# Transformer layer: sliding-window, dilated and memory attention, output projection, feed-forward network

A Trainium2 kernel in Tile, and a series of changes to it. Each change is traced through the code, then its result is given.

The kernel projects the prompt, runs three kinds of attention, and then the output projection and feed-forward stages, with a separate stream for the sample tokens. Window blocks (the A stream) and dilated blocks from `b_blocks` pass one at a time through `Attn.step`, a software pipeline in which a block's transposes come three steps and its `pv` five steps after its scores. Results go through DRAM scratch such as `obs` and `cat`, which `load_b` reads back for `combine` and the projection. The scheduler `sl` issues copies and stores a set number of ticks later; `flush_t` issues pending copies at once, and `bank` calls it before handing out the PSUM tile `T`. Semaphores come from dependency tracking in issue order, so what the code must get right is the order in which instructions are issued.

## The inputs

The reference program's inputs, by name, type and shape:

~~~text
x_prompt: float32 [1, 2048, 1024]
x_sample: float32 [8, 8, 1024]
cache_swa_k: float32 [1, 8, 128, 2, 64]
cache_swa_v: float32 [1, 8, 128, 2, 64]
cache_dil_k: float32 [1, 8, 2048, 6, 64]
cache_dil_v: float32 [1, 8, 2048, 6, 64]
cache_mem_k: float32 [1, 8, 256, 4, 64]
cache_mem_v: float32 [1, 8, 256, 4, 64]
mem_prompt: float32 [1, 256, 1024]
g_pre_mix: float32 [1, 1024]
w_in: float32 [1, 1024, 2048]
sinks: float32 [1, 2, 3]
w_mem_kv: float32 [1, 1024, 512]
w_o: float32 [1, 1024, 1024]
g_post_mix: float32 [1, 1024]
g_pre_ffn: float32 [1, 1024]
w_gate: float32 [1, 1024, 2816]
w_up: float32 [1, 1024, 2816]
w_down: float32 [1, 2816, 1024]
g_post_ffn: float32 [1, 1024]
~~~

## The kernel

This version passes the check below. Parts that the changes do not touch are left out, as marked.

~~~python
import heapq
from contextlib import ExitStack
import numpy as np
import concourse.bass as bass
import concourse.tile as tile
from concourse import mybir
from concourse._compat import with_exitstack
from concourse.masks import make_identity
F32 = mybir.dt.float32
F32R = mybir.dt.float32r
BF16 = mybir.dt.bfloat16
AF = mybir.ActivationFunctionType
OP = mybir.AluOpType
AX = mybir.AxisListType
PSUM = bass.MemoryType.PSUM
DRAM = bass.MemoryType.DRAM
D, SEQ, NB, NS = 1024, 2048, 8, 8
NT = SEQ // 128
TOK = SEQ + NB * NS
KT = D // 128
FF = 2816
NF = FF // 128
EPS = 1e-6
BIG = 3.0e38
NEG = -1.0e30
PAT = (1, 4, 16)
NKA = 640
NKB = 1408
# ... lines 29 to 36 left out
def constants():
# ... lines 38 to 48 left out
    pos = np.concatenate([np.arange(SEQ), np.tile(8192 + np.arange(NS), NB)]).astype(np.float32)
# ... lines 50 to 67 left out
    return {"c_masks": masks, "c_cs": cs.reshape(TOK, 64), "c_sel6": np.tile(sel6, (2, 1)),
            "c_fold": np.tile(np.eye(48, dtype=np.float32), (2, 1)), "c_sel4": sel4, "c_sel2": sel2, "c_smask": sm}
@with_exitstack
def body(ctx, tc, a, o, upto=9, dbg=None):
# ... lines 72 to 74 left out
    cst = ctx.enter_context(tc.tile_pool(name="cst", bufs=1))
    dram = ctx.enter_context(tc.tile_pool(name="dram", bufs=1, space=DRAM))
    def scratch(name, shape, dt=F32):
        return dbg[name] if name in dbg else dram.tile(shape, dt, name=name)
# ... lines 79 to 88 left out
    uts = dram.tile([NT + 1, 128, 2, KT, 128], F32, name="uts")
    hts = dram.tile([128, KT, TOK], F32, name="hts")
    pdk, pdv = o["p_dil_k"], o["p_dil_v"]
    sdk, sdv = o["s_dil_k"], o["s_dil_v"]
    idn = cst.tile([128, 128], F32, name="idn")
    make_identity(nc, idn)
    mhalf = cst.tile([128, 1], F32, name="mhalf")
    nc.gpsimd.memset(mhalf, -0.5)
    cs = cst.tile([128, NT + 1, 2, 32], F32, name="cs")
    gpm = cst.tile([128, KT], F32, name="gpm")
    def xrows(t):
        return a["x_prompt"][t * 128:(t + 1) * 128, :] if t < NT else a["x_sample"]
    def rows(t):
        return 128 if t < NT else 64
    def rstd(pool, ss, m=128):
        v = pool.tile([128, 1], F32, name="rs_v", bufs=3)
        r = pool.tile([128, 1], F32, name="rs_r", bufs=3)
# ... lines 106 to 109 left out
        def __init__(self):
            self.now, self.due, self.n, self.pend, self.last_t = 0, [], 0, [], 0
        def defer(self, k, fn):
            self.n += 1
            heapq.heappush(self.due, (self.now + k, self.n, fn))
        def defer_t(self, steps):
            steps = list(steps)
            self.pend.append(steps)
            def one():
                if steps:
                    steps.pop(0)()
                    if steps:
                        self.defer(1, one)
            self.defer(1, one)
        def flush_t(self, keep=0):
            while len(self.pend) > keep:
                steps = self.pend.pop(0)
                while steps:
                    steps.pop(0)()
        def tick(self):
            self.now += 1
            while self.due and self.due[0][0] <= self.now:
                heapq.heappop(self.due)[2]()
        def flush(self):
            while self.due:
                self.tick()
# ... lines 136 to 143 left out
    def rotary(pool, ps, out, t, nh, m):
        w = nh * 64
        t1 = pool.tile([128, 384], F32, name="rt1", bufs=1)
        t2 = pool.tile([128, 384], F32, name="rt2", bufs=1)
# ... lines 148 to 152 left out
        dup = lambda v, s: v[:, :, s:s + 1, :].to_broadcast([m, nh, nd, 32])
        def mul(x, i):
            nc.vector.tensor_mul(x[:m, :w].rearrange("p (a b) -> p a b", b=32), z3, tb(i))
        def last():
            nc.gpsimd.tensor_sub(out[:, :, :, 0:32], dup(v1, 0), dup(v2, 1))
            nc.vector.tensor_add(out[:, :, :, 32:64], dup(v1, 1), dup(v2, 0))
        return [lambda: mul(t1, 0), lambda: mul(t2, 1), last]
    def bank(ps, bufs=2):
        sl.flush_t(bufs - 1)
        sl.last_t = sl.now
        return ps.tile([128, 4, 128], F32, name="T", bufs=bufs)
    def transpose_half(src, dst, m, ps, h):
# ... lines 165 to 175 left out
    class Attn:
        def __init__(self, sb, ps, d_t, d_pv, nS, share, masked):
            self.sb, self.d_t, self.d_pv, self.share, self.masked = sb, d_t, d_pv, share, masked
            self.S = [ps.tile([128, 256], F32, name=f"S{i}", bufs=1) for i in range(nS)]
            self.T = ps.tile([128, 256], F32, name="PT", bufs=1)
            self.q, self.n, self.ns = [], 0, 0
        def step(self, b):
            q = self.q
            q.append(b)
            n = len(q) - 1
            def at(d):
                return q[n - d] if n >= d else None
            bt, bv = at(self.d_t), at(self.d_pv)
            bm, be = (at(1), at(2)) if self.masked else (b, b)
            if bt is not None:
                self.transposes(bt)
            if bv is not None:
                self.pv(bv)
                q[n - self.d_pv] = None
            if b is not None:
                if b.get("pre"):
                    b["pre"]()
                self.scores(b)
            if bm is not None:
                self.maximum(bm)
            if be is not None:
                self.exponentials(be)
            if bt is not None:
                self.evacuate(bt)
            if bv is not None and bv["post"]:
                bv["post"]()
        def scores(self, b):
            b["S"] = ps = self.S[self.ns % len(self.S)][:, :b["nk"]]
            self.ns += 1
            ov = b["oview"](ps)
            nc.tensor.matmul(ov, b["q"], b["k1"], start=True, stop=False)
            nc.tensor.matmul(ov, b["q"], b["k2"], start=False, stop=True)
        def maximum(self, b):
            b["P"] = P = self.sb.tile([128, 256], F32, name="P", bufs=self.d_t + (not self.masked))[:, :b["nk"]]
            if self.masked:
                nc.vector.tensor_tensor_reduce(P, b["S"], b["mask"], -1.0, b["init"], OP.add, OP.min, b["nm"])
            else:
                nc.vector.tensor_reduce(b["nm"], b["S"], axis=AX.X, op=OP.max, negate=True)
        def exponentials(self, b):
            src, scale = (b["P"], -1.0) if self.masked else (b["S"], 1.0)
            nc.scalar.activation(b["P"], src, AF.Exp, bias=b["nm"], scale=scale)
        def transposes(self, b):
            nk = b["nk"]
            b["T"] = pt = self.T[:, :nk]
            for j in range(0, nk, 128):
                nc.tensor.transpose(pt[:, j:j + 128], b["P"][:, j:j + 128], idn)
            self.n += 1
            b["act"] = self.n % self.share[1] < self.share[0]
        def evacuate(self, b):
            PT = b["PT"] = self.sb.tile([128, 256], F32, name="PTs", bufs=self.d_pv - self.d_t + 1)[:, :b["nk"]]
# ... lines 231 to 234 left out
        def pv(self, b):
            out = b["out"]()
            nj = b["nk"] // 128
            for j in range(nj):
                nc.tensor.matmul(out, b["PT"][:, j * 128:(j + 1) * 128], b["v"][j], start=j == 0, stop=j == nj - 1)
    ident_view = lambda ap: ap
    def stack_q(pt, qt):
        return [lambda: nc.scalar.activation(qt, pt, AF.Copy, scale=0.125),
                lambda: nc.vector.scalar_tensor_tensor(qt[64:128], pt[64:128], 0.125, qt[64:128].bitcast(F32),
                                                       op0=OP.mult, op1=OP.subtract)]
    s1 = tc.alloc_tile_pool(name="s1", bufs=2)
    w1 = tc.alloc_tile_pool(name="w1", bufs=1)
    st0 = tc.alloc_tile_pool(name="st0", bufs=1, side="right")
    ps1 = tc.alloc_tile_pool(name="ps1", bufs=2, space=PSUM)
    W1h = w1.tile([128, KT, NKB], F32R, name="W1h")
    W1l = w1.tile([128, KT, NKB], F32R, name="W1l")
    XT, UT, ZX = {}, {}, {}
    def load_x(t, pool=s1):
        x = XT[t] = pool.tile([128, D], F32, name="x", bufs=2 if pool is s1 else 1)
# ... lines 254 to 256 left out
    GB = [(640, 384, 0), (1024, 384, 384), (1408, 384, 768), (1792, 256, 1152)]
    def prep_norm(t, junk=None):
        x, m = XT[t], rows(t)
        if t not in UT and junk is None:
            UT[t] = s1.tile([128, 2, KT, 128], F32R, name="uT", bufs=2)
        junk = UT[t][:, 0].rearrange("p k m -> p (k m)") if junk is None else junk
        ss = s1.tile([128, 1], F32, name="ss", bufs=3)
# ... lines 264 to 266 left out
    def prep_T(t, h):
        if t not in UT:
            UT[t] = s1.tile([128, 2, KT, 128], F32R, name="uT", bufs=2)
# ... lines 270 to 273 left out
    def group1(t, g):
        c0, n, h0 = GB[g]
        m, ut = rows(t), UT[t]
        z = ps1.tile([128, 512], F32, name="z", bufs=3)[:m, :n]
# ... lines 278 to 293 left out
        if g < 2:
            zr = s1.tile([128, 384], F32, name="zr", bufs=2)
# ... lines 296 to 299 left out
        elif g == 2:
            zr = s1.tile([128, 384], F32, name="zr", bufs=2)
            sl.defer(1, lambda: nc.scalar.activation(zr[:m, :n], z, AF.Copy))
            sl.defer(3, lambda: store(zr))
        else:
            zr = ZX[t] = s1.tile([128, 4, 2, 64], F32, name="zx", bufs=4)
# ... lines 306 to 309 left out
    KKx = s1.tile([128, 4, 256], F32R, name="KKx", bufs=1)
    KLx = s1.tile([128, 4, 256], F32R, name="KLx", bufs=1)
    MV = s1.tile([128, 2, 4, 66], F32, name="MV", bufs=1)
# ... lines 313 to 315 left out
    def mem_kv():
        raw = {}
        def ld(i):
            raw[i] = s1.tile([128, 256], F32, name="wraw", bufs=3)
            k, c = i // 2, 256 * (i % 2)
            nc.sync.dma_start(raw[i], w_mem_v[:, k, c:c + 256])
        def ldx(i):
            x = s1.tile([128, D], F32, name="xm", bufs=1)
# ... lines 324 to 329 left out
        Wmh = wap.tile([128, KT, NKA], F32R, name="wah")
        Wml = wap.tile([128, KT, NKA], F32R, name="wal")
# ... lines 332 to 338 left out
        for i in range(2):
            mt = s1.tile([128, 2, KT, 128], F32R, name="um", bufs=1)
# ... lines 341 to 346 left out
            z = ps1.tile([128, 512], F32, name="z", bufs=3)
# ... lines 348 to 353 left out
            mk = s1.tile([128, 4, 2, 64], F32, name="mk", bufs=1)
            mv = s1.tile([128, 384], F32, name="zr", bufs=2)
# ... lines 356 to 370 left out
    def x_blocks(t):
# ... lines 372 to 375 left out
        qt = s1.tile([128, 4, 128], F32R, name="qxT", bufs=2)
        sl.defer_t(stack_q(pt, qt))
        ob = {}
        nm = s1.tile([128, 4], F32, name="nmx", bufs=2)
        def blk(h):
            def out():
                if h == 0:
                    ob["O"] = ps1.tile([128, 4, 66], F32, name="O", bufs=1)
                return ob["O"][:, h, :]
            def post():
                O = ob["O"]
                r = s1.tile([128, 4, 1], F32, name="rx", bufs=2)
                nc.vector.reciprocal(r, O[:, :, 64:65])
                ox = s1.tile([128, 4, 64], F32, name="ox", bufs=1)
                nc.vector.tensor_mul(ox, O[:, :, 0:64], r.to_broadcast([128, 4, 64]))
                sl.defer(2, lambda: nc.sync.dma_start(cat[t * 128:(t + 1) * 128, 768:1024], ox.rearrange("p h e -> p (h e)")))
            return dict(nk=256, oview=ident_view, q=qt[:, h, :], k1=KKx[:, h, :], k2=KLx[:, h, :],
                        nm=nm[:, h:h + 1],
                        v=[MV[:, i, h, :] for i in range(2)], out=out, post=post if h == 3 else None, pre=sl.flush_t if h == 0 else None)
# ... lines 395 to 398 left out
    def load_w(g, kk):
        c0, n, h0 = GB[g]
        raw = RAW0[g, kk] = st0.tile([128, 2, 384], F32, name=f"raw{g % 2}{kk}", bufs=1)
# ... lines 402 to 409 left out
    for g in range(2):
        for kk in range(0, KT, 2):
            load_w(g, kk)
        if g == 0:
# ... lines 414 to 417 left out
            UT[2] = st0.tile([128, 2, KT, 128], F32R, name="uT")
# ... lines 419 to 430 left out
    for g in range(4):
        for t in range(3):
            i = 0
            for _ in group1(t, g):
# ... lines 435 to 441 left out
                if g == 2 and t == 2 and i == 6:
                    prep_norm(3, st0.tile([128, 2, 384], F32, name="raw00", bufs=1).rearrange("p a b -> p (a b)").bitcast(BF16)[:, :D])
# ... lines 444 to 453 left out
    wap = tc.alloc_tile_pool(name="wA", bufs=1, side="right")
    WA, rawA = {}, {}
    def load_A(i):
        k, c = i // 3, 256 * (i % 3)
        n = min(256, NKA - c)
        rawA[i] = s1.tile([128, 256], F32, name="wraw", bufs=3)
        nc.sync.dma_start(rawA[i][:, :n], w_in_v[:, k, c:c + n])
    def split_A(i):
# ... lines 462 to 464 left out
        if i == 0:
            WA["h"] = wap.tile([128, KT, NKA], F32R, name="wah")
            WA["l"] = wap.tile([128, KT, NKA], F32R, name="wal")
        split_w(rawA.pop(i)[:, :n], WA["h"][:, k, c], WA["l"][:, k, c], gpm[:, k:k + 1])
    UA = {}
    def load_uT(t, pool):
        m = rows(t)
        UA[t] = pool.tile([128, 2, KT, 128], F32R, name="uT", bufs=2)
# ... lines 473 to 511 left out
    s2a = tc.alloc_tile_pool(name="s2a", bufs=2, side="right", reuse_waits="tile")
    KKa = s2a.tile([128, 2, 4, 128], F32R, name="KKa", bufs=1)
    KLa = s2a.tile([128, 2, 4, 128], F32R, name="KLa", bufs=1)
    VA = s2a.tile([128, 4, 2, 66], F32, name="VA", bufs=1)
    PZ = dict(ps=ps1, z=ps1, nz=3, nT=2)
    Aq = []
    def a_dense(t, g, ZT):
        m, slot, ut = rows(t), t % 4, UA[t]
        z = PZ["z"].tile([128, 512], F32, name="z", bufs=PZ["nz"])
# ... lines 521 to 525 left out
        if g == 0:
            ZT[t] = s2a.tile([128, 8, 2, 64], F32, name="za")
# ... lines 528 to 534 left out
        else:
            vt = s2a.tile([64, 2, 64], F32, name="vs", bufs=1)
        sl.defer(1, lambda: nc.scalar.activation(vt[:m], zv, AF.Copy))
        for i, f in enumerate(rotary(s2a, z[:m, :192], za[:m, 5:8], t, 3, m)):
            sl.defer(1 + i, f)
        def last():
# ... lines 541 to 551 left out
    QA = {}
    def a_transposes(t, i, ZT):
# ... lines 554 to 557 left out
        if i == 0:
            QA[t] = s2a.tile([128, 6, 128], F32R, name="qa")
            sl.defer_t(stack_q(pt, QA[t][:, 0:4]))
            sl.last_t += 1
            return
        q = stack_q(pt[:, 0:2], QA[t][:, 4:6])
        def k_hi():
            nc.scalar.activation(KKa[:, :, slot, :], pt[:, 2:4], AF.Copy)
        def k_lo():
            nc.vector.tensor_sub(KLa[:, :, slot, :], pt[:, 2:4], KKa[:, :, slot, :].bitcast(F32))
        sl.defer_t([q[0], k_hi, q[1], k_lo])
        sl.last_t += 3
        sl.defer(4, lambda: Aq.extend(a_blocks(t, QA.pop(t))))
    def a_gen():
        ZT = {}
        for t in range(NT + 1):
            for g in range(2):
                n = 0
                for _ in a_dense(t, g, ZT):
                    yield 1
                    n += 1
                    if t and n == 6:
                        while len(Aq) > 6 or sl.now < sl.last_t + 3:
                            yield 0
                        a_transposes(t - 1, g, ZT)
            if t + 2 <= NT:
                load_uT(t + 2, s2a)
    def a_blocks(t, qa):
        slot = t % 4
        nm = s2a.tile([128, 6], F32, name="nma", bufs=3)
        ob = {}
        def blk(h):
            kv = h // 3
            if t == 0:
                nk, ks, mask, vs = 128, slice(0, 1), masks[:, 128:256], [0]
            elif slot:
                nk, ks, mask, vs = 256, slice(slot - 1, slot + 1), masks[:, 0:256], [slot - 1, slot]
            else:
                nk, ks, mask, vs = 256, slice(0, 4, 3), masks[:, 128:384], [0, 3]
            def out():
                if h == 0:
                    ob["O"] = ps2.tile([128, 6, 66], F32, name="OA", bufs=1)
                return ob["O"][:, h, :]
            def post():
                O = ob["O"]
                e = s2a.tile([128, 6, 1], F32, name="ea", bufs=2)
                nc.vector.tensor_sub(e, nm[:, :, None], nsink[:, :, None])
                nc.scalar.activation(e, e, AF.Exp)
                nc.vector.tensor_add(e, O[:, :, 64:65], e)
                nc.vector.reciprocal(e, e)
                oa = s2a.tile([128, 6, 64], F32, name="oa", bufs=2)
                nc.vector.tensor_mul(oa, O[:, :, 0:64], e.to_broadcast([128, 6, 64]))
                sl.defer(1, lambda: nc.sync.dma_start(cat[t * 128:(t + 1) * 128, 0:384], oa.rearrange("p h e -> p (h e)")))
            return dict(nk=nk, oview=lambda x: x.rearrange("p (u j) -> p u j", j=128), q=qa[:, h, :],
                        k1=KKa[:, kv, ks, :], k2=KLa[:, kv, ks, :], mask=mask, init=nsink[:, h:h + 1], nm=nm[:, h:h + 1],
                        v=[VA[:, i, kv, :] for i in vs], out=out, post=post if h == 5 else None,
                        pre=sl.flush_t if h == 0 else None)
        return [blk(h) for h in range(6)]
    BH = {}
    def b_prep(h):
        st = BH[h] = {}
        c = slice(h * 64, h * 64 + 64)
        qv = qscr[:SEQ].rearrange("(t p) c -> p t c", p=128)
        kv = pdk.rearrange("(p t) c -> p t c", t=16)
        loaded = {}
        def load(what, i):
            n = loaded[what, i] = BP[0].tile([128, 8, 2, 64], F32, name="nat", bufs=3)
            src = (qv if what == "q" else kv)[:, 8 * i:8 * i + 8, c]
            for d in range(2):
                nc.sync.dma_start(n[:, :, d, :], src)
        def run(n):
            what, i = "kq"[n // 4], n % 4
            if n == 0:
                for nm in "QKL":
                    st[nm] = BP[h % 2].tile([128, 16, 128], F32R, name="B" + nm)
            s4 = slice(4 * i, 4 * i + 4)
            nat = loaded[what, i // 2]
            pt = bank(PZ["ps"], PZ["nT"])
            for j in range(4):
                nc.tensor.transpose(pt[:, j, :], nat[:, 4 * (i % 2) + j].rearrange("p d e -> p (d e)"), idn)
            if what == "q":
                sl.defer_t(stack_q(pt, st["Q"][:, s4]))
            else:
                sl.defer_t([lambda: nc.scalar.activation(st["K"][:, s4], pt, AF.Copy),
                            lambda: nc.vector.tensor_sub(st["L"][:, s4], pt, st["K"][:, s4].bitcast(F32))])
            if n == 1:
                load("q", 1)
        def loads():
            load("k", 0)
            load("k", 1)
            load("q", 0)
        return [loads] + [lambda n=n: run(n) for n in range(8)]
    def load_V(p, r):
        c = slice(p * 128, p * 128 + 128)
        dst = VB[r][:, :, 1:129]
        if r == 16:
            nc.sync.dma_start(dst, pdv.rearrange("(j c) e -> j c e", c=16)[:, :, c])
            return
        if r == 4:
            v = pdv.rearrange("(b j a c) e -> c b a j e", b=4, j=32, a=4, c=4)
        else:
            v = pdv.rearrange("(b j c) e -> b c j e", b=16, j=8, c=16)[None]
        for i in range(16):
            nc.sync.dma_start(dst[:, i, :], v[i // v.shape[1], i % v.shape[1], :, :, c])
    bn = [0]
    def b_blocks(h):
        st = BH[h]
        even = h % 2 == 0
        Q = st["Q"].rearrange("p t j -> p (t j)")
        os_ = {}
        def blk(pi, r, i):
# ... lines 669 to 680 left out
            def oview(x):
# ... lines 682 to 686 left out
                return x.rearrange("p (u a j) -> p u a j", u=2, j=n)
            nk = 128 if b == 0 else 256
            mask = masks[:, 128:256] if r == 16 else masks[:, mc + 256 - nk:mc + 256]
            vs = [i] if nk == 128 else [i - 1, i]
            e = i % 8
            if e == 0:
                os_["t"] = s2.tile([128, 8, 66], F32, name="OS", bufs=3)
            OS = os_["t"]
            n = bn[0]
            bn[0] += 1
            def store():
                u = i // 8
                if r == 16:
                    dst = obs[pi].rearrange("(i c) h e -> i c h e", c=16)[:, 8 * u:8 * u + 8, h, :]
                    nc.sync.dma_start(dst, OS)
                elif r == 4:
                    dst = obs[pi].rearrange("(b i c) h e -> i c b h e", b=4, c=4)[:, 2 * u:2 * u + 2, :, h, :]
                    for q in range(2):
                        nc.sync.dma_start(dst[:, q], OS[:, 4 * q:4 * q + 4])
                else:
                    dst = obs[pi].rearrange("(b i) h e -> i b h e", i=128)[:, 8 * u:8 * u + 8, h, :]
                    nc.sync.dma_start(dst, OS)
            def post():
                if n % 4 == 3:
                    nc.scalar.activation(OS[:, e - 3:e + 1, 0:65], OB[:, :, 0:65], AF.Copy)
                if e == 7:
                    sl.defer(1, store)
                if i == 15 and h in (1, 3):
                    load_V(h // 2 + 1, r)
            return dict(nk=nk, oview=oview, q=Q[:, qs], k1=keys(st["K"]), k2=keys(st["L"]),
                        mask=mask, init=BIG, nm=OS[:, e, 65:66],
                        v=[VB[r][:, x, 0:65] if even else VB[r][:, x, 65:130] for x in vs],
                        out=lambda: OB[:, n % 4, 0:65], post=post, pre=sl.flush_t if i == 0 else None)
        for pi, r in enumerate(PAT):
            for i in range(16):
                yield blk(pi, r, i)
    WO, R = {}, {}
    def bcast(pool, name, src, m=128):
        g = pool.tile([128, D], F32, name=name, bufs=1)
        nc.sync.dma_start(g[:m], bass.AP(tensor=src.tensor, offset=src.offset, ap=[[0, m], [1, D]]))
        return g
    CT, BST, CTT, X3, HN = {}, {}, {}, {}, {}
    def load_a(t):
        c, r0 = R["s"].tile([128, 512], F32, name="ca", bufs=3), t * 128
# ... lines 731 to 733 left out
    def load_b(t):
        r0 = t * 128
        b = BST[t] = R["s"].tile([128, 3, 6, 66], F32, name="bst", bufs=2)
        nc.sync.dma_start(b.rearrange("p a h e -> p a (h e)"), obs[:, r0:r0 + 128].rearrange("a p h e -> p a (h e)"))
        c = CT[t, 1] = R["s"].tile([128, 512], F32, name="cb", bufs=2)
        nc.sync.dma_start(c[:, :128], cat[r0:r0 + 128, 896:])
    def load_x3(t):
        X3[t] = R["n"].tile([128, D], F32, name="x3")
        nc.sync.dma_start(X3[t], xrows(t))
    def combine(t):
        b, ct = BST.pop(t), CT[t, 1]
        nt = R["s"].tile([128, 6], F32, name="c_nt", bufs=2)
        w = R["s"].tile([128, 3, 6], F32, name="c_w", bufs=2)
        l = R["s"].tile([128, 3, 6], F32, name="c_l", bufs=2)
        den = R["s"].tile([128, 6], F32, name="c_d", bufs=2)
        nm = b[:, :, :, 65]
        def s0():
            nc.vector.tensor_tensor(nt, nm[:, 0], nm[:, 1], op=OP.min)
            nc.vector.tensor_tensor(nt, nt, nm[:, 2], op=OP.min)
            nc.vector.tensor_sub(w, nt[:, None, :].to_broadcast([128, 3, 6]), nm)
            nc.scalar.activation(w, w, AF.Exp)
        def s1():
            nc.vector.tensor_mul(l[:, :, 0::2], w[:, :, 0::2], b[:, :, 0::2, 0])
            nc.vector.tensor_mul(l[:, :, 1::2], w[:, :, 1::2], b[:, :, 1::2, 64])
            nc.vector.tensor_add(den, l[:, 0], l[:, 1])
            nc.vector.tensor_add(den, den, l[:, 2])
            nc.vector.reciprocal(den, den)
            nc.vector.tensor_mul(w, w, den[:, None, :].to_broadcast([128, 3, 6]))
        def ov(par):
            return b[:, :, par::2, 1:65] if par == 0 else b[:, :, par::2, 0:64]
        def mul(par, eng):
            wv = w[:, :, par::2, None].to_broadcast([128, 3, 3, 64])
            eng.tensor_mul(ov(par), ov(par), wv)
        def add(par):
            cv = ct[:, 128:].rearrange("p (h e) -> p h e", e=64)[:, par::2]
            nc.vector.tensor_add(cv, ov(par)[:, 0], ov(par)[:, 1])
            nc.vector.tensor_add(cv, cv, ov(par)[:, 2])
        return [s0, s1, lambda: mul(0, nc.gpsimd), lambda: mul(1, nc.vector), lambda: add(1), lambda: add(0)]
    def split_T(src, dst, m, pt):
        for j in range(4):
            nc.tensor.transpose(pt[:, j, :m], src[:m, j * 128:(j + 1) * 128], idn[:m, :m])
        return [lambda: nc.scalar.activation(dst[:, 0, :, :m], pt[:, :, :m], AF.Copy),
                lambda: nc.vector.tensor_sub(dst[:, 1, :, :m], pt[:, :, :m], dst[:, 0, :, :m].bitcast(F32))]
    def cat_T(t, i):
        CTT[t, i] = R["s"].tile([128, 2, 4, 128], F32R, name=f"ctT{i}", bufs=2)
        pt = bank(PZ["ps"], PZ["nT"])
        sl.defer_t(split_T(CT.pop((t, i)), CTT[t, i], 128, pt))
# ... lines 781 to 786 left out
    def h_T(t, h):
        if h == 0:
            HT3[t] = R["n"].tile([128, KT, 128], F32, name="hT3")
# ... lines 790 to 793 left out
    def norms(t, m, pool, mix, ss, x, gpo, gpre, d):
        x1 = pool.tile([128, D], F32, name="x1")
        h = pool.tile([128, D], F32, name="hn")
        HN[t] = h
        rr = {}
        def sq(hf):
            junk = pool.tile([128, D], BF16, name="junk3")
# ... lines 801 to 804 left out
        def stt(hf):
            c = slice(512 * hf, 512 * hf + 512)
            nc.vector.scalar_tensor_tensor(x1[:m, c], mix[hf][:m], rr[0][:m], gpo[:m, c], op0=OP.mult, op1=OP.mult)
        def add(hf):
            c = slice(512 * hf, 512 * hf + 512)
            nc.gpsimd.tensor_add(x1[:m, c], x1[:m, c], x()[:m, c])
        def sq2():
            junk = pool.tile([128, D], BF16, name="junk3")
# ... lines 813 to 823 left out
    MIX = {}
    def outproj(t, i):
        ctT = CTT.pop((t, i))
        if i == 0:
            pool, tag, nb = (psz, "z", 2) if t % 3 == 0 and t < NT - 1 else (PZ["ps"], "mix", 4)
            MIX[t] = [pool.tile([128, 512], F32, name=tag, bufs=nb) for _ in range(2)]
        mix = MIX[t]
        for hf in range(2):
            c = slice(512 * hf, 512 * hf + 512)
            for j in range(4):
                if i and hf == 1 and j == 3:
                    ss = R["n"].tile([128, 3], F32, name="ss3", bufs=3)
                    norms(t, 128, R["n"], MIX.pop(t), ss, lambda: X3[t], R["gpo"], R["gpre"], {1: 5, NT - 2: 10, NT - 1: 5}.get(t, 2))(0)
                k = K3[4 * i + j]
                kstep(mix[hf], lambda j: ctT[:, 0, j, :], lambda j: ctT[:, 1, j, :],
                      lambda _: WO["h"][:, k, c], lambda _: WO["l"][:, k, c], j, j == 0 and i == 0, j == 3 and i == 1)
                yield
    def tail_gen():
        R["raw"] = tc.alloc_tile_pool(name="w3r", bufs=2, reuse_waits="tile")
        R["n"] = tc.alloc_tile_pool(name="s3n", bufs=1, side="right", reuse_waits="tile")
        w3 = WO["pool"] = tc.alloc_tile_pool(name="w3", bufs=1, side="right", reuse_waits="tile")
        R["s"] = tc.alloc_tile_pool(name="s3", bufs=1, side="right", reuse_waits="tile")
        WO["h"] = w3.tile([128, KT, D], F32R, name="Woh")
        WO["l"] = w3.tile([128, KT, D], F32R, name="Wol")
        raw = {}
        def ld(i):
            if i < KT:
                raw[i] = R["raw"].tile([128, D], F32, name="w3r", bufs=2)
# ... lines 852 to 893 left out
    s2 = tc.alloc_tile_pool(name="s2", bufs=2, reuse_waits="tile")
    psz = tc.alloc_tile_pool(name="psz", bufs=2, space=PSUM, side="right", reuse_waits="tile")
    ps2 = tc.alloc_tile_pool(name="ps2", bufs=1, space=PSUM, reuse_waits="tile")
    PZ.update(ps=ps2, z=psz, nz=2, nT=1)
    at = Attn(s2, ps2, 3, 5, 2, (2, 3), True)
    OB = ps2.tile([128, 4, 66], F32, name="OB")
    masks = s2.tile([128, 896], F32, name="masks", bufs=1)
    nc.sync.dma_start(masks, a["c_masks"])
    nsink = s2.tile([128, 6], F32, name="nsink", bufs=1)
    nc.sync.dma_start(nsink, bass.AP(tensor=a["sinks"].tensor, offset=a["sinks"].offset, ap=[[0, 128], [1, 6]]))
    nc.gpsimd.tensor_scalar(nsink, nsink, -1.0, None, op0=OP.mult)
    VB = {}
    for r in PAT:
        VB[r] = s2.tile([128, 16, 130], F32, name=f"VB{r}", bufs=1)
        nc.gpsimd.memset(VB[r][:, :, 0:130:129], 1.0)
    BP = {1: tc.alloc_tile_pool(name="bo", bufs=1, reuse_waits="tile")}
    BP[0] = tc.alloc_tile_pool(name="be", bufs=1, reuse_waits="tile")
# ... lines 911 to 930 left out
    for h in range(6):
# ... lines 932 to 934 left out
        for n, blk in enumerate(b_blocks(h)):
# ... lines 936 to 940 left out
            for x in todo:
                at.step(x)
                sl.tick()
                nslot += 1
                if ag is not None:
                    while na < na0 + (272 - na0) * nslot / 318:
                        r = next(ag, None)
# ... lines 948 to 955 left out
                elif tail is None and nslot > n_end + 8 and h == 5:
                    s2a.release()
                    wap.release()
                    tail = tail_gen()
                elif tail is not None:
                    next(tail, None)
            if n > 4 * (8 - len(prep)) + 12 and prep and sl.now >= sl.last_t + 3:
                prep.pop(0)()
            if n == 45:
                nxt = b_prep(h + 2) if h < 4 else []
                if nxt:
                    nxt.pop(0)()
    if dbg:
        print("A end", n_end, nslot, tail is None, len(Aq), ag is None)
    for _ in tail:
        sl.tick()
    for _ in range(5):
        at.step(None)
        sl.tick()
    sl.flush()
    load_b(0)
    load_b(1)
# ... lines 978 to 987 left out
    sfA = tc.alloc_tile_pool(name="sfA", bufs=2, reuse_waits="tile")
    GROUPS = [(0, 768), (768, 640), (1408, 704)]
    CH = [(0, 4), (4, 8), (8, 11), (11, 14), (14, 18), (18, 22)]
    hT = sfA.tile([128, 2, KT, 768], F32R, name="hT", bufs=1)
    class Weights:
        def __init__(self, jobs, load, split, nraw, nw, lag):
            self.jobs, self.load, self.split, self.nraw, self.nw, self.lag = jobs, load, split, nraw, nw, lag
            self.ld = self.sp = self.used = 0
            self.raw, self.w, self.at = {}, {}, {}
        def advance(self):
            n = self.sp
            if n < self.ld and sl.now >= self.at[n] + self.lag:
                if self.jobs[n][0] == "h":
                    if self.used == n:
# ... lines 1002 to 1011 left out
        def get(self, n):
            assert self.sp > n, (n, self.sp, self.ld, self.used)
            return self.w[n]
        def done(self, n):
            self.w.pop(n)
            assert self.used == n
            self.used += 1
# ... lines 1019 to 1022 left out
    def load_g(kind, x, f):
        raw = sfA.tile([128, KT, 128], F32, name="rawg", bufs=2)
# ... lines 1025 to 1030 left out
    def split_g(raw, kind, x, f):
# ... lines 1032 to 1034 left out
        else:
            w = sfA.tile([128, 2, KT, 128], F32R, name="wg", bufs=2)
# ... lines 1037 to 1039 left out
    WG = Weights(jobs_g, load_g, split_g, 2, 2, 8)
    ps3 = tc.alloc_tile_pool(name="ps3", bufs=2, space=PSUM, reuse_waits="tile")
# ... lines 1042 to 1045 left out
    cb = dict(zip(range(3, 15), combine(0) + combine(1)))
    n = 0
    for t in (1, 2):
        for _ in outproj(t, 0):
            sl.tick()
            if n in cb:
                cb[n]()
            if n == 4:
                cat_T(2, 0)
            if n == 10:
# ... lines 1056 to 1058 left out
    E = NT - 3
    for t in range(E + 1):
        duty = {2: [lambda: load_b(t + 2)], 5: [lambda: cat_T(t + 3, 0)]}
        if t:
            duty[9 if t == 1 else 3] = [lambda: load_x3(t)]
# ... lines 1064 to 1069 left out
        if t == 0:
            duty[2].append(lambda: cat_T(1, 1))
            duty[5].append(lambda: load_a(4))
            cb = {}
            parts = [(0, 1)]
        elif t < E:
            duty.setdefault(13, []).append(lambda: cat_T(t + 1, 1))
            cb = dict(zip(range(1, 7), combine(t + 1)))
            parts = [(t, 1), (t + 2, 0)]
            if t + 4 < NT:
# ... lines 1080 to 1113 left out
    O_AT = (1, 4)
    sf = tc.alloc_tile_pool(name="sf", bufs=1, reuse_waits="tile")
    PS = {}
    gpf = bcast(sf, "gpf", a["g_post_ffn"])
    Y = sf.tile([128, 6, D], F32, name="y")
    SSY = sf.tile([128, 6, 2], F32, name="ssy", bufs=2)
    sg = sf.tile([128, 768], F32, name="sg")
# ... lines 1121 to 1129 left out
    def load_d(kind, ch, k):
        raw = sf.tile([128, 512], F32, name="rawd", bufs=3)
        nc.sync.dma_start(raw, a["w_down" if kind == "d" else "w_o"][k * 128:k * 128 + 128, 512 * ch:512 * ch + 512])
        return raw
    def split_d(raw, *job):
        w = sf.tile([128, 2, 512], F32R, name="wd", bufs=5)
# ... lines 1136 to 1138 left out
    WD = Weights(jobs_d, load_d, split_d, 3, 5, 6)
    ACTS = {}
    def gu(gi, f):
        t0, nt = GROUPS[gi]
        hn = nt // 2
        for x in range(2):
            n = WG.used
            w = WG.get(n)
            if x == 1:
                ACTS[f] = sf.tile([128, 2, 768], F32R, name="act", bufs=4)
            for hf in range(2):
                c = slice(hf * hn, hf * hn + hn)
                z = psz.tile([128, 512], F32, name="z", bufs=2)[:, :hn]
# ... lines 1152 to 1157 left out
                else:
                    A = ACTS[f]
# ... lines 1160 to 1168 left out
    def load_x1(gi, i, pool=None, bufs=1):
        r0 = GROUPS[gi][0] + 128 * i
        m = min(128, TOK - r0)
        X1F[i] = (pool or sf).tile([128, D], F32, name="x1f", bufs=bufs)
        nc.sync.dma_start(X1F[i][:m], x1s[r0:r0 + m, :])
    def down(gi, ci):
# ... lines 1175 to 1178 left out
        for ch in range(2):
            cs_ = slice(512 * ch, 512 * ch + 512)
            n0 = WD.used
            for i in range(nm):
# ... lines 1183 to 1185 left out
                pd = PS["b"].tile([128, 512], F32, name="pd", bufs=3)[:128 if stack else m]
# ... lines 1187 to 1212 left out
    def finish(gi, i, m, ch):
# ... lines 1214 to 1218 left out
        def sq():
            junk = sf.tile([128, 512], BF16, name="junkf", bufs=1)
# ... lines 1221 to 1226 left out
        def stt(h):
# ... lines 1228 to 1230 left out
            else:
                nc.vector.scalar_tensor_tensor(y[:, c], y[:, c], st["r"][:m], gpf[:m, c], op0=OP.mult, op1=OP.mult)
        def add():
            (nc.vector if end and i >= 4 else nc.gpsimd).tensor_add(y[:, cc[1]], y[:, cc[1]], X1F[i][:m, cc[1]])
        def out():
# ... lines 1236 to 1246 left out
    def pick(pool, O, sel, r, nh, m, dst):
        t = pool.tile([48, 6, 64], F32, name="pk", bufs=1)
        u = pool.tile([48, 64], F32, name="pku", bufs=2)
# ... lines 1250 to 1253 left out
    def sbank():
        return PS["b"].tile([128, 512], F32, name="sT", bufs=2)
    def const(pool, name, m, w, c0=0):
        c = pool.tile([m, w], F32, name=name)
        nc.sync.dma_start(c, a["c_" + name][:, c0:c0 + w])
        return c
    def gen_x(ss):
        sel4 = const(ss, "sel4", 32, 4)
        qn = ss.tile([64, 256], F32, name="sxq", bufs=1)
        nc.sync.dma_start(qn, qxs)
        Qx = ss.tile([128, 2, 64, 4], F32, name="Qx")
        nc.gpsimd.memset(Qx, 0.0)
        K_, V_ = {}, {}
        def ld(b):
            if b < NB:
                K_[b] = ss.tile([128, 2, 256], F32, name="sxk", bufs=2)
                V_[b] = ss.tile([128, 2, 256], F32, name="sxv", bufs=2)
# ... lines 1271 to 1283 left out
        for b in range(NB):
# ... lines 1285 to 1290 left out
            kT = ss.tile([128, 2, 256], F32, name="sxkT", bufs=1)
# ... lines 1292 to 1296 left out
            P = ss.tile([32, 256], F32, name="sxP", bufs=1)
            st = ss.tile([32, 2], F32, name="sxs", bufs=2)
# ... lines 1299 to 1304 left out
            PT = ss.tile([128, 2, 32], F32, name="sxPT", bufs=1)
            nc.vector.tensor_copy(PT.rearrange("p a b -> p (a b)"), pt[:, :64])
            yield
            O = sbank()
# ... lines 1309 to 1314 left out
    def gen_a(ss):
        sel2, smask = const(ss, "sel2", 48, 2), const(ss, "smask", 48, 136, 408)
        qn = ss.tile([64, 6, 2, 64], F32, name="saq", bufs=1)
        for d in range(2):
            nc.sync.dma_start(qn[:, :, d, :], qas.rearrange("n (h e) -> n h e", e=64))
        kn = ss.tile([64, 128], F32, name="sakn", bufs=1)
        nc.sync.dma_start(kn, kas)
        ns = ss.tile([48, 1], F32, name="nsk")
        nc.sync.dma_start(ns, bass.AP(tensor=a["sinks"].tensor, offset=a["sinks"].offset, ap=[[0, 8], [1, 6], [1, 1]]))
        Qa = ss.tile([128, 64, 6], F32, name="Qa")
        nc.gpsimd.memset(Qa, 0.0)
        K_ = {}
        def ld(b):
            if b < NB:
                k = ss.tile([128, 128], F32, name="sak", bufs=2)
                v = ss.tile([128, 128], F32, name="sav", bufs=2)
                vn = ss.tile([8, 128], F32, name="savn", bufs=2)
# ... lines 1332 to 1347 left out
        knT = ss.tile([128, 64], F32, name="saknT")
# ... lines 1349 to 1351 left out
        for b in range(NB):
# ... lines 1353 to 1356 left out
            kT = ss.tile([128, 128], F32, name="sakT", bufs=1)
# ... lines 1358 to 1362 left out
            P = ss.tile([48, 136], F32, name="saP", bufs=1)
            st = ss.tile([48, 3], F32, name="sas", bufs=2)
# ... lines 1365 to 1372 left out
            PT = ss.tile([128, 2, 48], F32, name="saPT", bufs=1)
# ... lines 1374 to 1378 left out
            O = sbank()
# ... lines 1380 to 1384 left out
    def gen_b(ss):
        sel6, fold, smask = const(ss, "sel6", 96, 6), const(ss, "fold", 96, 48), const(ss, "smask", 48, 408)
        PTz = ss.tile([128, 13, 2, 48], F32R, name="PTz")
        zero = ss.tile([128, 384], F32, name="sbk0", bufs=1)
# ... lines 1389 to 1391 left out
        def products(k, q, out, m):
            t = ss.tile([128, 2, 384], F32, name="sbt", bufs=2)
            nc.gpsimd.tensor_mul(t[:m], k, q)
            sl.defer(5, lambda: nc.vector.tensor_reduce(out, t[:m].rearrange("p i (h e) -> p i h e", e=64), axis=AX.X, op=OP.add))
        def load_q(r0, g, m, ap):
            q = ss.tile([128, 2, 384], F32, name="sbq", bufs=2)
# ... lines 1398 to 1403 left out
        kn = ss.tile([128, 384], F32, name="sbk0", bufs=1)
        nc.sync.dma_start(kn[:64], knew)
        snT = ss.tile([64, 8, 6], F32, name="sbsnT", bufs=1)
# ... lines 1407 to 1420 left out
        sn = ss.tile([48, 64], F32, name="sbsn")
# ... lines 1422 to 1425 left out
        def near(c, b):
            if b < NB:
                t = K0[id(c), b] = ss.tile([128, 384], F32, name="sbk0", bufs=1)
# ... lines 1429 to 1432 left out
        def fetch():
            if seq:
                c, b, kind, i = key = seq.pop(0)
                c = kc if c == "k" else vc
                t = RAW[key] = ss.tile([128, 2, 384], F32, name="sbk", bufs=3)
# ... lines 1438 to 1449 left out
        for b in range(NB):
            sT = ss.tile([128, 3, 8, 6], F32, name="sbsT", bufs=1)
            vn = ss.tile([8, 384], F32, name="sbvn", bufs=1)
# ... lines 1453 to 1474 left out
            P = ss.tile([48, 408], F32, name="sbP", bufs=1)
            st = ss.tile([48, 3], F32, name="sbs", bufs=2)
# ... lines 1477 to 1486 left out
            def split(i):
                key = ("v", b, "m", (i - 1) // 2) if 0 < i < 5 else ("v", b, "f", (i - 5) // 2)
                raw = RAW[key][:, (i - 1) % 2] if i else K0[id(vc), b]
                w = parts[i] = ss.tile([128, 2, 384], F32R, name="sbv", bufs=3)
# ... lines 1491 to 1508 left out
            PTn = ss.tile([8, 48], F32, name="sbPn", bufs=1)
# ... lines 1510 to 1524 left out
            O = PS["b"].tile([128, 512], F32, name="sO", bufs=1)[:, :384]
# ... lines 1526 to 1539 left out
            t = ss.tile([128, 2, 384], F32, name="sbt", bufs=2)[:96, 0].rearrange("p (h e) -> p h e", e=64)
            u = ss.tile([96, 64], F32, name="pku", bufs=2)
# ... lines 1542 to 1546 left out
            u2 = ss.tile([48, 64], F32, name="pkv", bufs=2)
# ... lines 1548 to 1550 left out
    def sample():
        for gen in (gen_x, gen_a, gen_b):
            ss = tc.alloc_tile_pool(name="ss", bufs=1, side="right", reuse_waits="tile")
# ... lines 1554 to 1556 left out
    def sample_tail():
        st = PS["st"]
        ct = st.tile([64, D], F32, name="cts")
        nc.sync.dma_start(ct, cat[SEQ:, :])
        x = st.tile([128, D], F32, name="xs")
        nc.sync.dma_start(x[:64], a["x_sample"])
        gpo, gpre = bcast(st, "gpos", a["g_post_mix"], 64), bcast(st, "gpres", a["g_pre_ffn"], 64)
        ctT = st.tile([128, 2, KT, 64], F32R, name="ctTs")
        def trans(src, dst, split):
            for h in range(2):
                pt = sbank().rearrange("p (k m) -> p k m", m=128)[:, :4]
                if split:
                    fs = split_T(src[:, 512 * h:512 * h + 512], dst[:, :, 4 * h:4 * h + 4], 64, pt)
                else:
                    fs = h_half(src, dst, 64, pt, h)
                for f in fs:
                    f()
        def steps():
            for _ in range(24):
                yield
            trans(ct, ctT, True)
            for _ in range(6):
                yield
            PS["go"] = True
        return steps(), st, x, gpo, gpre, ctT, trans
    def o_stream(S):
        _, st, x, gpo, gpre, ctT, trans = S
        ss = st.tile([128, 3], F32, name="sss")
        mix = []
        for ch in range(2):
            z = PS["b"].tile([128, 512], F32, name="pd", bufs=3)
            mix.append(z)
            for k in range(KT):
                n = WD.used
                w = WD.get(n)
                kstep(z[:64], lambda j: ctT[:, 0, j, :], lambda j: ctT[:, 1, j, :], lambda j: w[:, 0], lambda j: w[:, 1],
                      k, k == 0, k == KT - 1)
                WD.done(n)
                yield
        sq = norms(NT, 64, st, mix, ss, lambda: x, gpo, gpre, 1)
        sq(0)
        def end():
            h = HN[NT]
            hs = st.tile([128, KT, 64], F32, name="hTs")
            trans(h, hs, False)
            nc.sync.dma_start(hts[:, :, SEQ:], hs)
            PS["st"].release()
            PS["sx"] = tc.alloc_tile_pool(name="sx", bufs=6, side="right", reuse_waits="tile")
        sl.defer(22, end)
# ... lines 1606 to 1611 left out
    for c_, o_ in (("cache_swa_k", "s_swa_k"), ("cache_swa_v", "s_swa_v")):
        shifts.append((o[o_][:, 0:120, :].rearrange("b r c -> b (r c)"), a[c_][:, 8:128, :].rearrange("b r c -> b (r c)")))
    sam = sample()
    S = {}
    nslot = 0
    def tick():
        n = PS["n"] = PS.get("n", 0) + 1
        sl.tick()
        WG.advance()
        WD.advance()
        if n in (15, 17, 28, 30):
            h_T(14 + (n > 20), n in (17, 30))
        if n == 40:
            sl.flush_t()
            ps3.release()
            R["n"].release()
            PS["b"] = tc.alloc_tile_pool(name="psf", bufs=2, space=PSUM, reuse_waits="tile")
        if n > 64 and n % (4 if n < 968 else 5) == 0 and "done" not in PS:
            if next(sam, 0) == 0:
                PS["done"] = True
                print("sample done", n) if dbg else None
                PS["st"] = tc.alloc_tile_pool(name="st", bufs=1, side="right", reuse_waits="tile")
                S["t"] = sample_tail()
        if "t" in S:
            next(S["t"][0], None)
        if n % 24 == 12 and shifts:
            nc.sync.dma_start(*shifts.pop(0))
    for gi in range(3):
        for ci, (f0, f1) in enumerate(CH):
            with_o = (gi, ci) == O_AT
            if with_o:
                print("O_AT at", PS["n"], "done" in PS, "go" in PS) if dbg else None
                while "go" not in PS:
                    tick()
                os_ = o_stream(S["t"])
# ... lines 1647 to 1654 left out
            if gi == 2 and ci == len(CH) - 1:
                for i in range(6):
                    load_x1(2, i, PS["sx"], 6)
            for _ in down(gi, ci):
                tick()
    sl.flush()
    while shifts:
        nc.sync.dma_start(*shifts.pop(0))
    PS["sx"].release()
    PS["b"].release()
    psz.release()
    sf.release()
    sfA.release()
INS = {"x_prompt": (SEQ, D), "x_sample": (64, D), "cache_swa_k": (8, 128, 128), "cache_swa_v": (8, 128, 128),
# ... lines 1669 to 1672 left out
OUTS = {"y_p": (SEQ, D), "y_s": (64, D), "p_swa_k": (128, 128), "p_swa_v": (128, 128), "p_dil_k": (SEQ, 384),
        "p_dil_v": (SEQ, 384), "p_mem_k": (256, 256), "p_mem_v": (256, 256), "s_swa_k": (8, 128, 128),
        "s_swa_v": (8, 128, 128), "s_dil_k": (8, 2048, 384), "s_dil_v": (8, 2048, 384)}
SHAPES = {"y_p": (1, SEQ, D), "y_s": (8, 8, D), "p_swa_k": (1, 1, 128, 2, 64), "p_swa_v": (1, 1, 128, 2, 64),
# ... lines 1677 to 1683 left out
def kernel(**inputs):
# ... lines 1685 to 1688 left out
    a = {k[3:]: nc.dram_tensor(k, v.shape, mybir.dt.from_np(v.dtype), kind="ExternalInput").ap() for k, v in arrays.items()}
    o = {k: nc.dram_tensor(f"out_{k}", s, F32, kind="ExternalOutput").ap() for k, s in OUTS.items()}
# ... lines 1691 to 1695 left out
~~~

## The check

Each version is built for the chip and then run in the instruction-level simulator with its race detector on. The run must end, and the outputs must be finite and agree with the reference within bounds. A version can fail by a data race (a PSUM bank conflict among them), a semaphore race, a deadlock, NaN or inf, wrong values, a read of memory that it has not written, or a refusal by the build. The simulator fills memory that was never written with NaN and refuses most reads of bytes that still belong to an earlier tile. Tile gives a tile its slot at its first write; tiles of one tag take their slots in the order in which the code first writes them, while other ready work may be reordered; a deadlock over slots is found when the kernel is built.

## Change 1, to the kernel above

~~~diff
--- before.py
+++ after.py
@@ -558,7 +558,6 @@
         if i == 0:
             QA[t] = s2a.tile([128, 6, 128], F32R, name="qa")
             sl.defer_t(stack_q(pt, QA[t][:, 0:4]))
-            sl.last_t += 1
             return
         q = stack_q(pt[:, 0:2], QA[t][:, 4:6])
         def k_hi():
@@ -566,7 +565,6 @@
         def k_lo():
             nc.vector.tensor_sub(KLa[:, :, slot, :], pt[:, 2:4], KKa[:, :, slot, :].bitcast(F32))
         sl.defer_t([q[0], k_hi, q[1], k_lo])
-        sl.last_t += 3
         sl.defer(4, lambda: Aq.extend(a_blocks(t, QA.pop(t))))
     def a_gen():
         ZT = {}
@@ -1043,16 +1041,16 @@
     R["gpo"] = bcast(R["n"], "gpo", a["g_post_mix"])
     R["gpre"] = bcast(R["n"], "gpre", a["g_pre_ffn"])
     load_x3(0)
-    cb = dict(zip(range(3, 15), combine(0) + combine(1)))
+    cb = dict(zip(range(12), combine(0) + combine(1)))
     n = 0
     for t in (1, 2):
         for _ in outproj(t, 0):
             sl.tick()
             if n in cb:
                 cb[n]()
-            if n == 4:
+            if n == 2:
                 cat_T(2, 0)
-            if n == 10:
+            if n == 8:
                 cat_T(0, 1)
             n += 1
     sl.flush_t()
@@ -1626,7 +1624,7 @@
             ps3.release()
             R["n"].release()
             PS["b"] = tc.alloc_tile_pool(name="psf", bufs=2, space=PSUM, reuse_waits="tile")
-        if n > 64 and n % (4 if n < 968 else 5) == 0 and "done" not in PS:
+        if n > 60 and n % (4 if n < 968 else 5) == 0 and "done" not in PS:
             if next(sam, 0) == 0:
                 PS["done"] = True
                 print("sample done", n) if dbg else None
~~~

The change drops both `sl.last_t` increments in `a_transposes`, runs the first `combine` steps and two `cat_T` calls earlier, and lets `sample` start four ticks sooner. Two things are to be checked: whether all copies into `QA`, `KKa` and `KLa` are issued before `scores` reads them and `T` is reused, and whether `add(0)` of `combine(0)` precedes `cat_T(0, 1)`.

`a_transposes(t, 1)` hands `[q[0], k_hi, q[1], k_lo]` to `sl.defer_t`, which issues one step per tick. `sl.last_t` feeds pacing tests such as `sl.now < sl.last_t + 3`, so without the increments another user of `T` can come while `k_lo` is pending. `bank` first calls `sl.flush_t(bufs - 1)`: with `nT=1` that issues every remaining step, and with `nT=2` it keeps one list, whose tile holds the other slot. A block with `h == 0` carries `pre=sl.flush_t`, which `step` calls before `scores`. All copies into `QA`, `KKa` and `KLa` therefore precede their reader.

Each `outproj(t, 0)` yields 2·4 = 8 times, so `n` runs from 0 to 15. The six steps of `combine(0)` now fall at 0 to 5, with `add(0)` at 5, and `cat_T(0, 1)` at 8 transposes a complete `ct`. `cat_T(2, 0)` at 2 has its two copies issued by 4, ahead of `outproj(2, 0)` at 8. `sample` first advances at tick 64, while `PS["b"]` exists from tick 40.

Verdict: it passes the check.

Result: the version passed the check.

## Change 2, to the kernel above

~~~diff
--- before.py
+++ after.py
@@ -709,7 +709,7 @@
             def post():
                 if n % 4 == 3:
                     nc.scalar.activation(OS[:, e - 3:e + 1, 0:65], OB[:, :, 0:65], AF.Copy)
-                if e == 7:
+                if e == 7 or e == 3 and r == 1 and h == 5:
                     sl.defer(1, store)
                 if i == 15 and h in (1, 3):
                     load_V(h // 2 + 1, r)
~~~

The change makes `post` in `b_blocks` also defer `store` at `e == 3` when `r == 1` and `h == 5`. Two things are to be checked: whether every element of `OS` that this `store` reads has been written when it is issued, and whether `obs` holds the final values of both halves of each `OS` before `load_b` reads them.

`OS` is `[128, 8, 66]` with `bufs=3`. Column 65 is filled block by block through `nm`, but columns 0 to 64 are written only in `post` when `n % 4 == 3`: entries 0 to 3 at `e == 3`, entries 4 to 7 at `e == 7`. The added `sl.defer(1, store)` goes out in the `sl.tick()` right after the step that ran the `post` of `e == 3`. For `r == 1`, `store` ends in `nc.sync.dma_start(dst, OS)`, which reads the whole tile, and the `post` of `e == 7` is at least four steps away. Heads 0 to 4 have already taken 5·6 = 30 `OS` tiles from three slots, so `OS[:, 4:8, 0:65]` still holds bytes of an earlier `OS` when the DMA reads it.

The `store` at `e == 7` has the same `u = i // 8` and so the same `dst`, is issued later, and `load_b(0)` stands behind `sl.flush()`. `obs` would end with final values and a chip would not be harmed. The rule against reading an earlier tile's bytes is broken at the first added `store`.

Verdict: it reads memory that it has not written, or goes out of bounds.

Result: the version read memory that it had not written, or went out of bounds.

~~~text
RuntimeError: Attempt to read data for sbuf tensor OS_9595 (id: 1402) accessed memory that's potentially conflicting with
  - OS_9089 (line 693, id: 1322)
~~~

## Change 3, on top of change 1

~~~diff
--- before.py
+++ after.py
@@ -175,6 +175,7 @@
         nc.tensor.matmul(ps, ul(j), wh(j), start=False, stop=stop)
     class Attn:
         def __init__(self, sb, ps, d_t, d_pv, nS, share, masked):
+            self.ps = ps
             self.sb, self.d_t, self.d_pv, self.share, self.masked = sb, d_t, d_pv, share, masked
             self.S = [ps.tile([128, 256], F32, name=f"S{i}", bufs=1) for i in range(nS)]
             self.T = ps.tile([128, 256], F32, name="PT", bufs=1)
@@ -221,7 +222,10 @@
             nc.scalar.activation(b["P"], src, AF.Exp, bias=b["nm"], scale=scale)
         def transposes(self, b):
             nk = b["nk"]
-            b["T"] = pt = self.T[:, :nk]
+            pt = self.T
+            if self.masked and self.n % 2 and sl.now >= sl.last_t + 3 and not any(sl.pend):
+                pt = self.ps.tile([128, 4, 128], F32, name="T", bufs=1).rearrange("p a b -> p (a b)")
+            b["T"] = pt = pt[:, :nk]
             for j in range(0, nk, 128):
                 nc.tensor.transpose(pt[:, j:j + 128], b["P"][:, j:j + 128], idn)
             self.n += 1
@@ -558,6 +562,7 @@
         if i == 0:
             QA[t] = s2a.tile([128, 6, 128], F32R, name="qa")
             sl.defer_t(stack_q(pt, QA[t][:, 0:4]))
+            sl.last_t += 1
             return
         q = stack_q(pt[:, 0:2], QA[t][:, 4:6])
         def k_hi():
@@ -565,6 +570,7 @@
         def k_lo():
             nc.vector.tensor_sub(KLa[:, :, slot, :], pt[:, 2:4], KKa[:, :, slot, :].bitcast(F32))
         sl.defer_t([q[0], k_hi, q[1], k_lo])
+        sl.last_t += 3
         sl.defer(4, lambda: Aq.extend(a_blocks(t, QA.pop(t))))
     def a_gen():
         ZT = {}
@@ -715,7 +721,7 @@
                         mask=mask, init=BIG, nm=OS[:, e, 65:66],
                         v=[VB[r][:, x, 0:65] if even else VB[r][:, x, 65:130] for x in vs],
                         out=lambda: OB[:, n % 4, 0:65], post=post, pre=sl.flush_t if i == 0 else None)
-        for pi, r in enumerate(PAT):
+        for pi, r in sorted(enumerate(PAT), reverse=(PAT[0] == 1) == (h == 5)):
             for i in range(16):
                 yield blk(pi, r, i)
     WO, R = {}, {}
@@ -959,6 +965,8 @@
                     next(tail, None)
             if n > 4 * (8 - len(prep)) + 12 and prep and sl.now >= sl.last_t + 3:
                 prep.pop(0)()
+            if h == 5 and n > 45:
+                load_b(n - 46)
             if n == 45:
                 nxt = b_prep(h + 2) if h < 4 else []
                 if nxt:
@@ -971,8 +979,6 @@
         at.step(None)
         sl.tick()
     sl.flush()
-    load_b(0)
-    load_b(1)
     R["raw"].release()
     BP[1].release()
     ps2.release()
@@ -1624,7 +1630,7 @@
             ps3.release()
             R["n"].release()
             PS["b"] = tc.alloc_tile_pool(name="psf", bufs=2, space=PSUM, reuse_waits="tile")
-        if n > 60 and n % (4 if n < 968 else 5) == 0 and "done" not in PS:
+        if n > 64 and n % (4 if n < 968 else 5) == 0 and "done" not in PS:
             if next(sam, 0) == 0:
                 PS["done"] = True
                 print("sample done", n) if dbg else None
~~~

The change lets `Attn.transposes` alternate onto `T`, restores the `sl.last_t` increments and the sample threshold, reverses the pattern order for `h == 5`, and moves `load_b` into that loop. Two things are to be checked: whether each `store` covering the rows of `load_b(0)` and `load_b(1)` is issued before them, and whether `T` has no unissued reader when `Attn.transposes` takes it.

For `h == 5` the `sorted` call reverses the order to 16, 4, 1, so the `r == 1` blocks are n = 32 to 47. `load_b(0)` and `load_b(1)` read rows 0 to 255 of all three patterns. In pattern 0 those rows belong to `u` = 0, whose last block is n = 39. With `d_pv` 5 its `post` runs by the step of n = 44, and the tick there issues `store`. The `r == 4` blocks end at 31 and are stored by 36, the `r == 16` blocks end at 15 and are stored by 20, and head 4 drains in the first steps of head 5. The loads at 46 and 47 come after all of these, and tracking makes them wait for the stores' completion.

`any(sl.pend)` is false only when every deferred list is empty, and a step leaves its list as it is issued, so no deferred copy out of `T` remains. A `T` taken by `transposes` is read by `evacuate` within the same `step`, which calls no `bank`. No reader is outstanding when the slot is taken.

Verdict: it passes the check.

Result: the version passed the check.

## Change 4, to the kernel above

~~~diff
--- before.py
+++ after.py
@@ -558,7 +558,6 @@
         if i == 0:
             QA[t] = s2a.tile([128, 6, 128], F32R, name="qa")
             sl.defer_t(stack_q(pt, QA[t][:, 0:4]))
-            sl.last_t += 1
             return
         q = stack_q(pt[:, 0:2], QA[t][:, 4:6])
         def k_hi():
@@ -566,7 +565,6 @@
         def k_lo():
             nc.vector.tensor_sub(KLa[:, :, slot, :], pt[:, 2:4], KKa[:, :, slot, :].bitcast(F32))
         sl.defer_t([q[0], k_hi, q[1], k_lo])
-        sl.last_t += 3
         sl.defer(4, lambda: Aq.extend(a_blocks(t, QA.pop(t))))
     def a_gen():
         ZT = {}
@@ -1629,7 +1627,6 @@
         if n > 64 and n % (4 if n < 968 else 5) == 0 and "done" not in PS:
             if next(sam, 0) == 0:
                 PS["done"] = True
-                print("sample done", n) if dbg else None
                 PS["st"] = tc.alloc_tile_pool(name="st", bufs=1, side="right", reuse_waits="tile")
                 S["t"] = sample_tail()
         if "t" in S:
@@ -1640,7 +1637,6 @@
         for ci, (f0, f1) in enumerate(CH):
             with_o = (gi, ci) == O_AT
             if with_o:
-                print("O_AT at", PS["n"], "done" in PS, "go" in PS) if dbg else None
                 while "go" not in PS:
                     tick()
                 os_ = o_stream(S["t"])
~~~

The change removes both `sl.last_t` increments in `a_transposes` and deletes two debug prints. Two things are to be checked: whether `bank` issues every pending copy out of `T` before the next transposes write that slot, and whether `QA[t]`, `KKa` and `KLa` are fully written, in issue order, before `scores` reads them for the blocks added to `Aq`.

After the switch to `ps2`, `PZ` gives `nT=1`, so `bank` runs `sl.flush_t(0)` before `ps.tile`. `flush_t` pops each list in `sl.pend` and calls all its remaining steps. Without the increments the gate `sl.last_t + 3` can open after three of the four steps of `[q[0], k_hi, q[1], k_lo]`; the fourth, `k_lo`, is then issued inside `bank`, ahead of the transposes into the next `T`. Before the switch, `nT=2` keeps one list, and its tile is in the other slot. The slot is free of unissued readers either way.

`Aq.extend` is deferred by 4 ticks when the list of `i` = 1 is made, and the list of `i` = 0 is older. Blocks enter `Aq` in order from `blk(0)`, whose `pre` is `sl.flush_t`, and `step` calls `b["pre"]()` before `self.scores(b)`. Whatever part of `QA[t]`, `KKa` or `KLa` is pending is issued there, before the first matmul of the six blocks. The deleted prints stand behind `if dbg else None` and emit no instruction.

Verdict: it passes the check.

Result: the version passed the check.

## Change 5, on top of change 3

~~~diff
--- before.py
+++ after.py
@@ -965,8 +965,8 @@
                     next(tail, None)
             if n > 4 * (8 - len(prep)) + 12 and prep and sl.now >= sl.last_t + 3:
                 prep.pop(0)()
-            if h == 5 and n > 45:
-                load_b(n - 46)
+            if h == 5 and n in (43, 45):
+                load_b(n // 2 - 21)
             if n == 45:
                 nxt = b_prep(h + 2) if h < 4 else []
                 if nxt:
~~~

The change issues `load_b(0)` at `n == 43` and `load_b(1)` at `n == 45` of the last head, instead of at 46 and 47. Two things are to be checked: whether the `store` of the `r == 1` blocks 0 to 7 into `obs` is issued before `load_b(0)` reads those rows, and whether `tail_gen` has allocated `R["s"]` by `n == 43`.

In `step`, `at(self.d_pv)` with `d_pv` 5 is the block appended five steps earlier, and its `post` runs in that step. For `h == 5` the `r == 1` pattern is last, so its blocks 0 to 7 are n = 32 to 39. The A blocks use tiles of `s2a`, released before `tail_gen` starts, so each `n` here makes one step. Block 7 enters at n = 39, its `post` runs at n = 44, and `sl.defer(1, store)` issues the store in that tick. `load_b(0)` is issued at the end of n = 43, one iteration earlier. A load issued ahead of a store does not wait for it, so it reads rows 0 to 127 of pattern 0, head 5, in `obs` before anything was written there. Those bytes are still NaN. `load_b(1)` at 45 comes behind the store.

`tail_gen` allocates `R["s"]` at its start, once `h == 5` and `nslot > n_end + 8`. The pace term reaches 272 at slot 318, and 6·48 + 16·6 = 384 steps, less the few A blocks stepped before `nslot` starts counting, put n = 43 somewhat below slot 380. The pool exists; the missing `store` decides.

Verdict: it produces NaN or inf.

Result: the version produced NaN or inf.

~~~text
NonfiniteError: obs_70 has 8448 nan elements, 5.555555555555555%
~~~

## Change 6, on top of change 3

~~~diff
--- before.py
+++ after.py
@@ -713,7 +713,7 @@
             def post():
                 if n % 4 == 3:
                     nc.scalar.activation(OS[:, e - 3:e + 1, 0:65], OB[:, :, 0:65], AF.Copy)
-                if e == 7:
+                if e == 7 or e == 3 and r == 1 and h == 5:
                     sl.defer(1, store)
                 if i == 15 and h in (1, 3):
                     load_V(h // 2 + 1, r)
~~~

The change adds a deferred `store` at `e == 3` for the `r == 1` blocks of head 5, beside the one at `e == 7`. Two things are to be checked: whether `OS[:, 4:8]` is written before the added `store` reads the whole tile, and whether the `e == 7` `store` puts final values in `obs` before `load_b(0)` and `load_b(1)` read them.

For `h == 5` the `r == 1` pattern is last, so its block with `i` = 3 is n = 35 and the one with `i` = 7 is n = 39. `post` follows a block by `d_pv` 5 steps, at n = 40 and n = 44 with one step per `n`. At n = 40 the scalar copy has filled `OS[:, 0:4, 0:65]`, and `maximum` has filled column 65 of the eight entries. `OS[:, 4:8, 0:65]` gets its only writer at n = 44. The added `store` leaves in the tick of n = 40, and its `nc.sync.dma_start(dst, OS)` covers all eight entries. With `bufs=3` and 34 earlier `OS` tiles, the unwritten half still carries an earlier tile's bytes, and that read is refused.

The `store` at `e == 7` has the same `dst`, `u` = 0, and is issued at n = 44. `load_b(0)` and `load_b(1)` follow at 46 and 47, so `obs` would hold final values for them. A chip would not be harmed; the simulator's rule on bytes of an earlier tile is what fails.

Verdict: it reads memory that it has not written, or goes out of bounds.

Result: the version read memory that it had not written, or went out of bounds.

~~~text
RuntimeError: Attempt to read data for sbuf tensor OS_10078 (id: 1493) accessed memory that's potentially conflicting with
  - OS_9755 (line 697, id: 1427)
~~~

## Change 7, to the kernel above

~~~diff
--- before.py
+++ after.py
@@ -175,6 +175,7 @@
         nc.tensor.matmul(ps, ul(j), wh(j), start=False, stop=stop)
     class Attn:
         def __init__(self, sb, ps, d_t, d_pv, nS, share, masked):
+            self.ps = ps
             self.sb, self.d_t, self.d_pv, self.share, self.masked = sb, d_t, d_pv, share, masked
             self.S = [ps.tile([128, 256], F32, name=f"S{i}", bufs=1) for i in range(nS)]
             self.T = ps.tile([128, 256], F32, name="PT", bufs=1)
@@ -221,7 +222,10 @@
             nc.scalar.activation(b["P"], src, AF.Exp, bias=b["nm"], scale=scale)
         def transposes(self, b):
             nk = b["nk"]
-            b["T"] = pt = self.T[:, :nk]
+            pt = self.T
+            if self.masked and self.n % 2 and sl.now >= sl.last_t + 3 and not any(sl.pend):
+                pt = self.ps.tile([128, 4, 128], F32, name="T", bufs=1).rearrange("p a b -> p (a b)")
+            b["T"] = pt = pt[:, :nk]
             for j in range(0, nk, 128):
                 nc.tensor.transpose(pt[:, j:j + 128], b["P"][:, j:j + 128], idn)
             self.n += 1
@@ -1629,7 +1633,6 @@
         if n > 64 and n % (4 if n < 968 else 5) == 0 and "done" not in PS:
             if next(sam, 0) == 0:
                 PS["done"] = True
-                print("sample done", n) if dbg else None
                 PS["st"] = tc.alloc_tile_pool(name="st", bufs=1, side="right", reuse_waits="tile")
                 S["t"] = sample_tail()
         if "t" in S:
@@ -1640,7 +1643,6 @@
         for ci, (f0, f1) in enumerate(CH):
             with_o = (gi, ci) == O_AT
             if with_o:
-                print("O_AT at", PS["n"], "done" in PS, "go" in PS) if dbg else None
                 while "go" not in PS:
                     tick()
                 os_ = o_stream(S["t"])
~~~

The change lets `Attn.transposes` use the `T` tile for alternate masked blocks when no deferred copies are pending, and deletes two debug prints. Two things are to be checked: whether the `sl.pend` and `sl.last_t` test ensures every reader of the previous `T` tile is already issued, and whether `evacuate` reads `b["T"]` before any later `bank` call takes that slot.

A `bank` user puts its copies out of `T` on a list through `sl.defer_t`, and that list stays in `sl.pend` until it is flushed. Steps leave it by `steps.pop(0)()`, which issues them at once, so `not any(sl.pend)` means that every listed copy has been issued. `sl.now >= sl.last_t + 3` adds at least three ticks since the last `bank`. The new request uses `self.ps`, which is `ps2`, with the same tag, shape and `bufs=1` as `bank`, so it shares that one slot and adds no PSUM bank. No reader of the previous tile is left to be issued.

`step` calls `transposes(bt)` and later `evacuate(bt)` in one call. Between them stand `pv`, `pre`, `scores`, `maximum` and `exponentials`; `pre` is `sl.flush_t`, and none of them calls `bank`. `prep` and the A generator run after `at.step` returns, so the read of `b["T"]` is issued before any later `bank`. The loop over `j` writes exactly the `nk` columns that the slice `pt[:, :nk]` exposes. The deleted prints emit nothing.

Verdict: it passes the check.

Result: the version passed the check.

## Change 8, to the kernel above

~~~diff
--- before.py
+++ after.py
@@ -558,7 +558,6 @@
         if i == 0:
             QA[t] = s2a.tile([128, 6, 128], F32R, name="qa")
             sl.defer_t(stack_q(pt, QA[t][:, 0:4]))
-            sl.last_t += 1
             return
         q = stack_q(pt[:, 0:2], QA[t][:, 4:6])
         def k_hi():
@@ -566,7 +565,6 @@
         def k_lo():
             nc.vector.tensor_sub(KLa[:, :, slot, :], pt[:, 2:4], KKa[:, :, slot, :].bitcast(F32))
         sl.defer_t([q[0], k_hi, q[1], k_lo])
-        sl.last_t += 3
         sl.defer(4, lambda: Aq.extend(a_blocks(t, QA.pop(t))))
     def a_gen():
         ZT = {}
@@ -768,7 +766,7 @@
             cv = ct[:, 128:].rearrange("p (h e) -> p h e", e=64)[:, par::2]
             nc.vector.tensor_add(cv, ov(par)[:, 0], ov(par)[:, 1])
             nc.vector.tensor_add(cv, cv, ov(par)[:, 2])
-        return [s0, s1, lambda: mul(0, nc.gpsimd), lambda: mul(1, nc.vector), lambda: add(1), lambda: add(0)]
+        return [s0, s1, lambda: mul(0, nc.gpsimd if t > 1 else nc.vector), lambda: mul(1, nc.vector), lambda: add(1), lambda: add(0)]
     def split_T(src, dst, m, pt):
         for j in range(4):
             nc.tensor.transpose(pt[:, j, :m], src[:m, j * 128:(j + 1) * 128], idn[:m, :m])
@@ -1626,7 +1624,7 @@
             ps3.release()
             R["n"].release()
             PS["b"] = tc.alloc_tile_pool(name="psf", bufs=2, space=PSUM, reuse_waits="tile")
-        if n > 64 and n % (4 if n < 968 else 5) == 0 and "done" not in PS:
+        if n > 60 and n % (4 if n < 968 else 5) == 0 and "done" not in PS:
             if next(sam, 0) == 0:
                 PS["done"] = True
                 print("sample done", n) if dbg else None
~~~

The change removes both `sl.last_t` increments in `a_transposes`, moves an early `combine` multiply to `nc.vector`, and lowers the sample threshold to `n > 60`. Two things are to be checked: whether the copies into `QA`, `KKa` and `KLa` are issued before `scores` reads them and `T` is reused, and whether `sample` at tick 64 uses only pools and PSUM already released to it.

The list `[q[0], k_hi, q[1], k_lo]` is issued over four ticks, while `sl.last_t + 3` now opens after three. A `bank` call at that point runs `sl.flush_t(bufs - 1)`; with `nT=1` it issues `k_lo` before `T` is handed out. `blk(0)` of `a_blocks` has `pre=sl.flush_t`, called in `step` ahead of `scores`, so `QA`, `KKa` and `KLa` have all their copies issued before the six blocks read them.

The first tick with `n > 60` and `n % 4 == 0` is 64. At tick 40 the code has run `ps3.release()` and `R["n"].release()` and put `psf` in `PS["b"]`; the last `h_T` came at 30. The tags of `psf` need 3 + 2 + 1 banks for `pd`, `sT` and `sO`, and `psz` holds 2 for `z`, which makes the 8 banks of PSUM. `sample` allocates its own `ss` pool, so it stands 24 ticks behind the releases it needs. In `combine(0)`, `mul(0)` on `nc.vector` at n = 5 still precedes `add(0)` at 8, and tracking orders the pair through `b`.

Verdict: it passes the check.

Result: the version passed the check.
